# A change to a kernel

A Trainium2 kernel in Tile for eight cores. Each change is traced through the code before it is run; then its result is given, and at the end why.

## The inputs

From the reference program:

~~~python
D_MODEL = 1024
BATCH = 1
SEQ = 512
DEPTH = 2
HEAD_DIM = 64
N_TOK_HEADS = 12
TOK_W = N_TOK_HEADS * HEAD_DIM
N_MEM_HEADS = 4
MEM_W = N_MEM_HEADS * HEAD_DIM
MIX_W = TOK_W + MEM_W
N_MEM = 256
Q_BLOCK = 128
DECAY_LORA = 64
AAA_LORA = 64
GATE_LORA = 128
RWKV_SHIFT_W = 3 * TOK_W + DECAY_LORA + AAA_LORA + GATE_LORA
RWKV_IN_W = RWKV_SHIFT_W + MEM_W
FOX_IN_W = 4 * TOK_W + N_TOK_HEADS + MEM_W
N_EXPERTS = 64
TOP_K = 6
D_EXPERT = 256
D_SHARED = 256
ROUTED_SCALE = 2.5
EXPERT_BLOCK = 128
N_FOX_LAYERS = (DEPTH + 1) // 2
N_RWKV_LAYERS = DEPTH // 2
DEEPNORM_ALPHA = (2 * DEPTH) ** 0.25
DEEPNORM_BETA = (8 * DEPTH) ** -0.25
LN_EPS = 1e-5
GN_EPS = 64e-5
kernel_name = 'hybrid_fox_rwkv7_memxattn_moe_deepnorm'
~~~

The reference program's inputs, by name, type and shape, before any split over the cores:

~~~text
x: bfloat16 [1, 512, 1024]
mem: bfloat16 [1, 256, 1024]
mem_ln_g: bfloat16 [1024]
mem_ln_b: bfloat16 [1024]
w_mem_kv: bfloat16 [1024, 512]
fox_w_in: bfloat16 [1, 1024, 3340]
fox_b_f: bfloat16 [1, 12]
rwkv_w_in: bfloat16 [1, 1024, 2816]
rwkv_mu: bfloat16 [1, 2560]
rwkv_w0: bfloat16 [1, 768]
rwkv_w2: bfloat16 [1, 64, 768]
rwkv_a0: bfloat16 [1, 768]
rwkv_a2: bfloat16 [1, 64, 768]
rwkv_g2: bfloat16 [1, 128, 768]
rwkv_k_k: bfloat16 [1, 768]
rwkv_k_a: bfloat16 [1, 768]
rwkv_r_k: bfloat16 [1, 12, 64]
rwkv_lnx_g: bfloat16 [1, 768]
rwkv_lnx_b: bfloat16 [1, 768]
w_out: bfloat16 [2, 1024, 1024]
ln1_g: bfloat16 [2, 1024]
ln1_b: bfloat16 [2, 1024]
w_router: bfloat16 [2, 1024, 64]
router_bias: bfloat16 [2, 64]
w_exp_gate: bfloat16 [2, 64, 1024, 256]
w_exp_up: bfloat16 [2, 64, 1024, 256]
w_exp_down: bfloat16 [2, 64, 256, 1024]
w_sh_gate: bfloat16 [2, 1024, 256]
w_sh_up: bfloat16 [2, 1024, 256]
w_sh_down: bfloat16 [2, 256, 1024]
ln2_g: bfloat16 [2, 1024]
ln2_b: bfloat16 [2, 1024]
~~~

## The kernel

This version passes the check below. Parts that the changes do not touch are left out, as marked.

~~~python
import numpy as np
from contextlib import ExitStack
from concourse import mybir
import concourse.bass as bass
from concourse.kernels.custom_comms import mesh
F32 = mybir.dt.float32
BF = mybir.dt.bfloat16
AL = mybir.AluOpType
AF = mybir.ActivationFunctionType
AX = mybir.AxisListType
RG = [list(range(8))]
C8 = ("core_a", "core_b", "hbm")
ALPHA = float(4 ** 0.25)
SRC = [0, 2, 3, 4, 6, 7]
SLOTS = 512
W = 96
NE = 8
_DBG = None
def input_shard_spec():
    e = (None, C8, None, None)
    return {
        "w_exp_gate": e, "w_exp_up": e, "w_exp_down": e,
        "mem": (None, C8, None),
    }
class Kern:
    def __init__(self, tc, ins, outs):
        self.tc, self.nc, self.ins, self.out = tc, tc.nc, ins, outs[0]
    def dbg(self, name, ap):
        if _DBG is None:
            return
        t = self.nc.dram_tensor("dbg_" + name, list(ap.shape), ap.dtype)
        self.nc.sync.dma_start(out=t[:], in_=ap)
        _DBG.append("dbg_" + name)
    def pst(self, shape=(128, 512), dt=F32):
        return self.ps.tile(list(shape), dt, name="pst", tag="b")
    def warm(self, n):
        for _ in range(n):
            w = self.pst()
            self.nc.tensor.matmul(w[:], lhsT=self.idb[:], rhs=self.wz[:], start=True, stop=True)
    def consts(self, pe, late):
        nc, p = self.nc, self.per
        g = nc.gpsimd
        def sel(out, in_, pattern, cm, op, fill, base=0):
            g.affine_select(out, in_, pattern=pattern, compare_op=op, fill=fill, base=base, channel_multiplier=cm)
        if not late:
            zf = pe.tile([128, 128], F32, name="zf")
            g.memset(zf[:], 0.0)
            self.idf = p.tile([128, 128], F32, name="idf")
            sel(self.idf[:], zf[:], [[-1, 128]], 1, AL.not_equal, 1.0)
            self.idb = p.tile([128, 128], BF, name="idb")
            nc.vector.tensor_copy(self.idb[:], self.idf[:])
            self.neg = p.tile([128, 128], BF, name="neg")
            sel(self.neg[:], zf[:], [[-1, 128]], 1, AL.is_ge, -1e30)
            self.wz = p.tile([128, 512], BF, name="wz")
            g.memset(self.wz[:], 0.0)
            self.mh = p.tile([128, 1], F32, name="mh")
            nc.vector.memset(self.mh[:], -0.5)
            return
        onef = pe.tile([128, 128], F32, name="onef")
        g.memset(onef[:], 1.0)
        self.U1 = p.tile([128, 128], BF, name="U1")
        sel(self.U1[:], onef[:], [[1, 128]], -1, AL.is_gt, 0.0)
        self.U0 = pe.tile([128, 128], BF, name="U0")
        sel(self.U0[:], onef[:], [[1, 128]], -1, AL.is_ge, 0.0)
        self.L1 = pe.tile([128, 128], BF, name="L1")
        sel(self.L1[:], onef[:], [[-1, 128]], 1, AL.is_gt, 0.0)
        self.oneb = p.tile([128, 128], BF, name="oneb")
        nc.vector.memset(self.oneb[:], 1.0)
        self.iota = p.tile([128, 128], BF, name="iota")
        it32 = pe.tile([128, 128], F32, name="it32")
# ... lines 71 to 73 left out
        for m in (2, 4, 8, 16, 32, 64):
            t0 = pe.tile([128, 128], BF, name="bdt%d" % m)
            sel(t0[:], onef[:], [[-m, 128 // m], [0, m]], 1, AL.is_ge, 0.0)
            t = (p if m == 64 else pe).tile([128, 128], BF, name="bd%d" % m)
# ... lines 78 to 82 left out
        while n < 128:
            t = p.tile([128, 128], BF, name="ll%d" % n)
# ... lines 85 to 89 left out
        self.bob = p.tile([128, 128], BF, name="bob")
        nc.vector.tensor_scalar(self.bob[:], bd[64][:], 1.0 / 64, None, op0=AL.mult)
        self.cen = p.tile([128, 128], BF, name="cen")
        nc.vector.tensor_tensor(self.cen[:], self.idb[:], self.bob[:], op=AL.subtract)
        self.um = p.tile([128, 2, 128], BF, name="um")
        nc.vector.tensor_scalar(self.um[:, 0], self.U1[:], -1.0, None, op0=AL.mult)
        nc.vector.tensor_copy(self.um[:, 1], self.U0[:])
        self.cst = p.tile([128, 2], F32, name="cst")
        nc.vector.memset(self.cst[:, 0:1], float(15 * np.log(2.0)))
        nc.vector.memset(self.cst[:, 1:2], 64e-5)
        self.one8 = p.tile([128, 8], F32, name="one8")
        nc.vector.memset(self.one8[:], 1.0)
        self.slotid = p.tile([128, 4], F32, name="slotid")
        g.iota(self.slotid[:], [[128, 4]], base=0, channel_multiplier=1, allow_small_or_imprecise_dtypes=True)
        self.sel4 = p.tile([128, 4, 64], BF, name="sel4")
        self.selt = p.tile([128, 16], BF, name="selt")
# ... lines 106 to 112 left out
    def layer_norm(self, pool, x, gb, n, out, w=1024):
        nc = self.nc
        st = pool.tile([n, 2, 6], F32, name="lnst", tag="lnst")
        for i in range(2):
            nc.vector.bn_stats(st[:, i], x[:, i * 512:(i + 1) * 512])
        mv = pool.tile([n, 2], F32, name="lnmv", tag="lnmv")
        nc.vector.bn_aggr(mv[:], st[:].rearrange("p a b -> p (a b)"))
        rs = pool.tile([n, 2], F32, name="lnrs", tag="lnrs")
# ... lines 121 to 127 left out
    def load_gb(self, gv, bv, n, name):
        nc = self.nc
        t = self.per.tile([n, 2, 1024], BF, name=name, tag="gb", bufs=2)
        self.gated(t[:, 0], gv.partition_broadcast(n))
        self.gated(t[:, 1], bv.partition_broadcast(n))
        return t
    def build(self):
        tc, nc, ins = self.tc, self.nc, self.ins
# ... lines 136 to 142 left out
        self.xm = self.per.tile([64, 1024], F32, name="xm")
        with tc.sbuf_pool(name="m0", bufs=1) as m0:
            with tc.sbuf_pool(name="mE", bufs=1) as mE:
# ... lines 146 to 150 left out
                self.rwkv_loads()
            with tc.sbuf_pool(name="mL", bufs=1, reuse_waits="tile") as mL:
                self.fox_b(mL)
        self.dbg("xm1", self.xm[:])
# ... lines 155 to 160 left out
    def gated(self, out, in_):
        d = self.nc.sync.dma_start(out=out, in_=in_)
        if len(self.wq) >= 2:
            self.tc.add_manual_dep(d.ins, self.wq[-2].ins.name, mybir.DependencyInfo(mybir.DependencyClass.Sync, mybir.DependencyReason.DATA), reason="load depth")
        self.wq.append(d)
        return d
    def mix0_loads(self, p, pe):
        nc, ins = self.nc, self.ins
        hp = self.hp
        q, a = nc.sync, nc.scalar
        self.xnat = pe.tile([128, 4, 1024], BF, name="xnat")
        xd = ins["x"][0].rearrange("(j p) f -> p j f", p=128)
        w = ins["fox_w_in"][0]
        self.wf = p.tile([128, 8, 4, 128], BF, name="wfox")
        self.mem = pe.tile([32, 1024], BF, name="memx")
        self.memgb = pe.tile([32, 2, 1024], BF, name="memgb")
        self.wkv = pe.tile([128, 8, 512], BF, name="wkv")
        self.wfl = p.tile([128, 8, 64], BF, name="wfl")
        nc.vector.memset(self.wfl[:], 0.0)
        self.bf = p.tile([64, 1], BF, name="bfb")
        nc.vector.memset(self.bf[:], 0.0)
        self.xown = p.tile([64, 1024], BF, name="xown")
        self.wqm = self.per.tile([128, 8, 256], BF, name="wqm", tag="wqm")
        self.wo = self.per.tile([128, 8, 1024], BF, name="wo", tag="wo")
# ... lines 185 to 201 left out
    def load_experts(self, L):
        nc, ins = self.nc, self.ins
        wsh = self.per.tile([128, 8, 2, 256], BF, name="wsh", tag="wsh")
        wsd = self.per.tile([128, 2, 1024], BF, name="wsd", tag="wsd")
        wr = self.per.tile([128, 8, 64], BF, name="wr", tag="wr")
        rb = self.per.tile([64, 64], BF, name="rb", tag="rb")
# ... lines 208 to 217 left out
        for e in range(NE):
            if L == 1 and e == 5:
                self.gb2n = self.load_gb(ins["ln2_g"][1], ins["ln2_b"][1], 64, "gb21")
            wg = self.wp.tile([128, 8, 256], BF, name="wg", tag="wg")
            wu = self.wp.tile([128, 8, 256], BF, name="wu", tag="wu")
            wd = self.wp.tile([128, 2, 1024], BF, name="wd", tag="wd")
# ... lines 224 to 228 left out
    def late_loads(self):
        pass
    def hilo(self, ps, hi, lo):
        nc = self.nc
        nc.scalar.activation(hi, ps, AF.Copy)
        nc.vector.tensor_tensor(lo, ps, hi, op=AL.subtract)
    def mem_kv(self, p):
        nc, tc = self.nc, self.tc
        mf = p.tile([32, 1024], F32, name="memf", tag="memf")
        nc.vector.tensor_copy(mf[:], self.mem[:])
        self.layer_norm(p, mf[:], self.memgb, 32, mf[:])
        mT = p.tile([128, 8, 2, 32], BF, name="mT")
        kts = p.tile([128, 2, 32], F32, name="kts")
        vs = p.tile([32, 256], F32, name="vs")
        self.kTm = self.per.tile([128, 2, 256], F32, name="kTm")
        self.vm = self.per.tile([128, 2, 256], F32, name="vm")
        def one():
            pt = self.pst([128, 8, 32])
            for k in range(8):
                nc.tensor.transpose(pt[:, k], mf[:, k * 128:(k + 1) * 128], self.idf[0:32, 0:32])
            self.hilo(pt[:], mT[:, :, 0], mT[:, :, 1])
# ... lines 250 to 267 left out
    def mem_q(self, p, xTo, hl):
        nc = self.nc
        qT = p.tile([128, 2, 64], F32, name="qTm", tag="qTm")
        for m in range(2):
            pq = self.pst([128, 64 * hl])
            for k in range(8):
                nc.tensor.matmul(pq[:], lhsT=self.wqm[:, k, m * 128:(m + 1) * 128], rhs=xTo[:, k], start=(k == 0), stop=(k == 7))
            nc.scalar.activation(qT[:, m], pq[:, 0:64], AF.Copy, scale=0.125)
            if hl == 2:
                nc.vector.scalar_tensor_tensor(qT[:, m], pq[:, 64:128], 0.125, qT[:, m], op0=AL.mult, op1=AL.add)
        return qT
    def mem_units(self, p, qT, mo):
        nc = self.nc
        def unit(h):
            b = (h % 2) * 64
            d = {}
            def A():
                s = self.pst([64, 256])
                nc.tensor.matmul(s[:], lhsT=qT[b:b + 64, h // 2], rhs=self.kTm[b:b + 64, h // 2], start=True, stop=True)
                nm = p.tile([64, 2], F32, name="mnm", tag="mnm", bufs=3)
                nc.vector.reduce_max(nm[:, 0:1], s[:], axis=AX.X, negate=True)
                pp = p.tile([64, 256], F32, name="mpp", tag="mpp", bufs=2)
                nc.scalar.activation(pp[:], s[:], AF.Exp, bias=nm[:, 0:1], accum_out=nm[:, 1:2])
                d["nm"], d["pp"] = nm, pp
            def C():
                pT = self.pst([128, 2, 64])
                ppv = d["pp"][:].rearrange("q (m j) -> q j m", j=2)
                for j in range(2):
                    nc.tensor.transpose(pT[:, j], ppv[:, j], self.idf[0:64, 0:64])
                d["pTs"] = p.tile([128, 2, 64], F32, name="mpT", tag="mpT", bufs=2)
                nc.vector.tensor_copy(d["pTs"][:], pT[:])
                nc.vector.reciprocal(d["nm"][:, 1:2], d["nm"][:, 1:2])
            def D():
                o = self.pst([64, 64])
                for j in range(2):
                    nc.tensor.matmul(o[:], lhsT=d["pTs"][:, j], rhs=self.vm[:, j, h * 64:(h + 1) * 64], start=(j == 0), stop=(j == 1))
                nc.scalar.activation(mo[:, h * 64:(h + 1) * 64], o[:], AF.Copy, scale=d["nm"][:, 1:2])
            return A, C, D
        return [unit(h) for h in range(4)]
    def mem_out(self, p, mo, nh=2):
        nc = self.nc
        pt = self.pst([128, 2, 64])
        for m in range(2):
            nc.tensor.transpose(pt[:, m], mo[:, m * 128:(m + 1) * 128], self.idf[0:64, 0:64])
        if nh == 1:
            mx = p.tile([128, 2, 64], BF, name="memx_h")
            nc.vector.tensor_copy(mx[:], pt[:])
            return mx
        mx = p.tile([128, 2, 2, 64], BF, name="memx_hl")
        self.hilo(pt[:], mx[:, :, 0], mx[:, :, 1])
        return mx[:].rearrange("p m a t -> p m (a t)")
    def skew(self, us):
        for t in range(len(us) + 2):
            for st in range(3):
                if 0 <= t - st < len(us):
                    us[t - st][st]()
    def send_mix(self, p, mixs, nh=2):
        mr = p.tile([128, 8, 64 * nh], BF, name="mixr")
        src = mixs[:].rearrange("p s a t -> p s (a t)") if nh == 2 else mixs[:]
        mesh.tile_mesh_alltoall_device(self.tc, mr[:], src, replica_groups=RG)
        return mr
    def out_proj(self, p, mr, mx, gb, nh=2, tx="xa"):
        nc = self.nc
        xa = p.tile([64, 1024], F32, name="xa", tag=tx)
        pos = [self.pst([64 * nh, 512]), self.pst([64 * nh, 512])]
        kt = [(mx[:, 0], 6), (mx[:, 1], 7)] + [(mr[:, SRC[i]], i) for i in range(6)]
        for hf in range(2):
            sl = slice(hf * 512, (hf + 1) * 512)
            for i, (l, k) in enumerate(kt):
                nc.tensor.matmul(pos[hf][:], lhsT=l, rhs=self.wo[:, k, sl], start=(i == 0), stop=(i == 7))
            nc.vector.scalar_tensor_tensor(xa[:, sl], self.xm[:, sl], ALPHA, pos[hf][0:64], op0=AL.mult, op1=AL.add)
            if nh == 2:
                nc.vector.tensor_tensor(xa[:, sl], xa[:, sl], pos[hf][64:128], op=AL.add)
        self.layer_norm(p, xa[:], gb, 64, self.xm[:])
    def fox_a(self, p, pe):
        nc = self.nc
        E = mybir.EngineType
        kv1, kv2 = self.mem_kv(pe)
        nc.scalar.preload_act_table_set("natural_log_exp_and_others")
        xT = p.tile([128, 8, 512], BF, name="xT")
        xTo = p.tile([128, 8, 64], BF, name="xTo")
        qa = [p.tile([128, 512], F32, name="qa%d" % h) for h in range(2)]
        ka = [p.tile([128, 512], F32, name="ka%d" % h) for h in range(2)]
# ... lines 351 to 354 left out
        bff = p.tile([64, 1], F32, name="bff")
        nc.vector.tensor_copy(bff[:], self.bf[:])
        nc.gpsimd.tensor_copy(self.xm[:], self.xown[:])
        with self.tc.manual_schedule(engines={E.PE}):
            kv1()
            for j in range(4):
                pt = self.pst([128, 8, 128], BF)
                for k in range(8):
                    nc.tensor.transpose(pt[:, k], self.xnat[:, j, k * 128:(k + 1) * 128], self.idb[:])
                nc.vector.tensor_copy(xT[:, 0:4, j * 128:(j + 1) * 128], pt[:, 0:4])
                nc.scalar.activation(xT[:, 4:8, j * 128:(j + 1) * 128], pt[:, 4:8], AF.Copy)
            kv2()
            pf = self.pst([64, 512])
            for k in range(8):
                nc.tensor.matmul(pf[:], lhsT=self.wfl[:, k], rhs=xT[:, k], start=(k == 0), stop=(k == 7))
            az = pe.tile([64, 512], F32, name="az")
            nc.scalar.activation(az[:], pf[:], AF.Abs, bias=bff[:])
            nc.scalar.activation(az[:], az[:], AF.Exp, scale=-1.0)
            nc.scalar.activation(az[:], az[:], AF.Ln, bias=1.0)
            mz = pe.tile([64, 512], F32, name="mz")
            nc.vector.tensor_scalar(mz[:], pf[:], bff[:], 0.0, op0=AL.add, op1=AL.min)
            nc.vector.tensor_tensor(mz[:], mz[:], az[:], op=AL.subtract)
            nc.vector.memset(az[:], 1.0)
            cc = pe.tile([64, 512], F32, name="cc", tag="memf")
            nc.vector.tensor_tensor_scan(cc[:], az[:], mz[:], 0.0, op0=AL.mult, op1=AL.add)
            for i, (dst, sc) in enumerate(((qa, 0.125), (ka, 1.0))):
                pq = self.pst()
                for k in range(8):
                    nc.tensor.matmul(pq[:], lhsT=self.wf[:, k, i], rhs=xT[:, k], start=(k == 0), stop=(k == 7))
                nc.scalar.activation(dst[0][0:64], pq[0:64], AF.Copy, scale=sc)
                nc.vector.tensor_scalar(dst[1][0:64], pq[64:128], sc, None, op0=AL.mult)
            for h in range(2):
                nc.vector.tensor_scalar(ka[h][64:65], cc[32 * h:32 * h + 1], -1.0, None, op0=AL.mult)
            vn = p.tile([128, 4, 128], F32, name="vn")
            og = p.tile([128, 4, 128], F32, name="og")
            for j in range(4):
                pv = self.pst([128, 256])
                for k in range(8):
                    nc.tensor.matmul(pv[:], lhsT=xT[:, k, j * 128:(j + 1) * 128], rhs=self.wf[:, k, 2:4].rearrange("p a f -> p (a f)"), start=(k == 0), stop=(k == 7))
                nc.vector.tensor_copy(vn[:, j], pv[:, 0:128])
                nc.scalar.activation(og[:, j], pv[:, 128:256], AF.Tanh, scale=0.5)
            nc.vector.tensor_scalar(og[:], og[:], 0.5, 0.5, op0=AL.mult, op1=AL.add)
            pt = self.pst([128, 8, 64], BF)
            for k in range(8):
# ... lines 399 to 401 left out
    def fox_b(self, p):
        nc, tc = self.nc, self.tc
        qa, ka, vn, og, xTo = self.fo
        mixs = p.tile([128, 8, 2, 64], BF, name="mixs")
        oall = p.tile([128, 4, 128], F32, name="oall")
        gb = self.gb10
        def unit(qb, h):
            n = (qb + 1) * 128
            d = {}
            def A():
                s = self.pst()
                nc.tensor.matmul(s[:, 0:n], lhsT=qa[h][:, qb * 128:qb * 128 + 128], rhs=ka[h][:, 0:n], start=True, stop=False)
                nc.tensor.matmul(s[:, n - 128:n], lhsT=self.idb[:], rhs=self.neg[:], start=False, stop=True)
                nm = p.tile([128, 2], F32, name="nm", tag="nm", bufs=4)
                nc.vector.reduce_max(nm[:, 0:1], s[:, 0:n], axis=AX.X, negate=True)
                pp = p.tile([128, 512], F32, name="pp", tag="pp", bufs=2)
                nc.scalar.activation(pp[:, 0:n], s[:, 0:n], AF.Exp, bias=nm[:, 0:1], accum_out=nm[:, 1:2])
                d["nm"], d["pp"] = nm, pp
            def C():
                pT = self.pst()
                for b in range(qb + 1):
                    nc.tensor.transpose(pT[:, b * 128:(b + 1) * 128], d["pp"][:, b * 128:(b + 1) * 128], self.idf[:])
                pTs = p.tile([128, 512], F32, name="pTs", tag="pTs", bufs=3)
                m = (n // 256) * 128
                if m:
                    nc.scalar.activation(pTs[:, 0:m], pT[:, 0:m], AF.Copy)
                nc.vector.tensor_copy(pTs[:, m:n], pT[:, m:n])
                nc.vector.reciprocal(d["nm"][:, 1:2], d["nm"][:, 1:2])
                d["pTs"] = pTs
            def D():
                o = self.pst([128, 64])
                for b in range(qb + 1):
                    nc.tensor.matmul(o[:], lhsT=d["pTs"][:, b * 128:(b + 1) * 128], rhs=vn[:, b, h * 64:(h + 1) * 64], start=(b == 0), stop=(b == qb))
                nc.vector.scalar_tensor_tensor(oall[:, qb, h * 64:(h + 1) * 64], o[:], d["nm"][:, 1:2], og[:, qb, h * 64:(h + 1) * 64], op0=AL.mult, op1=AL.mult)
            def E():
                if h:
                    pt = self.pst([128, 128])
                    nc.tensor.transpose(pt[:], oall[:, qb], self.idf[:])
                    ptv = pt[:].rearrange("p (s t) -> p s t", s=2)
                    self.hilo(ptv, mixs[:, 2 * qb:2 * qb + 2, 0], mixs[:, 2 * qb:2 * qb + 2, 1])
                    if qb == 0:
                        d["mr"] = self.send_mix(p, mixs)
            return A, C, D, E, d
        us = [unit(qb, h) for qb in (3, 2, 1, 0) for h in range(2)]
        E = mybir.EngineType
        with tc.manual_schedule(engines={E.PE, E.Activation, E.DVE}):
            qT = self.mem_q(p, xTo, 1)
            mo = p.tile([64, 256], F32, name="mo", tag="mo")
            mu = self.mem_units(p, qT, mo)
            allu = us + [u + (None, None) for u in mu]
            for t in range(len(allu) + 3):
                for st in range(4):
                    if 0 <= t - st < len(allu) and allu[t - st][st] is not None:
                        allu[t - st][st]()
            mx = self.mem_out(p, mo)
            self.out_proj(p, us[-1][4]["mr"], mx, gb)
    def split_T(self, p, tag):
        nc = self.nc
        xt = p.tile([128, 2, 8, 64], BF, name="xhl", tag=tag)
        pt = self.pst([128, 8, 64])
        for k in range(8):
            nc.tensor.transpose(pt[:, k], self.xm[:, k * 128:(k + 1) * 128], self.idf[0:64, 0:64])
        self.hilo(pt[:], xt[:, 0], xt[:, 1])
        return xt
    def moe(self, L):
        tc, nc, ins = self.tc, self.nc, self.ins
        wsh, wsd, wr, rb = self.wm
        we = self.we
        V, S, T = nc.vector, nc.scalar, nc.tensor
        E = mybir.EngineType
        gb2 = self.gb2
        with tc.sbuf_pool(name="moe%d" % L, bufs=1, reuse_waits="tile") as p:
            xs = p.tile([64, 1024], BF, name="xs")
            S.activation(xs[:], self.xm[:], AF.Copy)
            xa = p.tile([128, 4, 1024], BF, name="xall")
            ga = p.tile([128, 4, 128], BF, name="gall")
            es3 = ExitStack()
            cc = es3.enter_context(tc.collective(replica_groups=RG, shared_outs=[xa[:], ga[:]], sems=2))
            i0 = cc.remote_dma_broadcast_einops(xa[:], xs[:], remote_sem=cc.sems[0], repeat="R (p j) f -> S (R p) j f", sizes=dict(p=16, j=4))
            P = p.tile([128, 4, SLOTS + W], BF, name="P")
            YT = p.tile([128, 8, SLOTS + W], BF, name="YT")
            xt = self.split_T(p, "xhl")
            pl = self.pst([64, 64])
            for k in range(8):
                for v in range(2):
                    T.matmul(pl[:], lhsT=xt[:, v, k], rhs=wr[:, k], start=(k == 0 and v == 0), stop=(k == 7 and v == 1))
            sc = p.tile([64, 64], F32, name="sc")
            S.activation(sc[:], pl[:], AF.Tanh, scale=0.5)
            V.tensor_scalar(sc[:], sc[:], 0.5, 0.5, op0=AL.mult, op1=AL.add)
            sb = p.tile([64, 64], F32, name="sb")
            V.tensor_tensor(sb[:], sc[:], rb[:], op=AL.add)
            m8 = p.tile([64, 8], F32, name="m8")
            V.max(m8[:], sb[:])
            gs1 = p.tile([64, 2], F32, name="gs1")
            V.scalar_tensor_tensor(sc[:], sb[:], m8[:, 5:6], sc[:], op0=AL.is_ge, op1=AL.mult)
# ... lines 497 to 499 left out
            gm = p.tile([64, 128], BF, name="gm")
# ... lines 501 to 505 left out
            es3.close()
            nc.gpsimd.memset(YT[:], 0.0)
            V.memset(P[:], 0.0)
            ph = self.pst([128, 4, 64])
            for m in range(4):
                for k in range(8):
                    T.matmul(ph[:, m], lhsT=wsh[:, k, m // 2, (m % 2) * 128:(m % 2) * 128 + 128], rhs=xt[:, 0, k], start=(k == 0), stop=(k == 7))
            hs0 = p.tile([128, 2, 64], F32, name="hs0")
            S.activation(hs0[:], ph[:, 0:2], AF.Silu)
            hsh = p.tile([128, 2, 64], BF, name="hsh")
            V.tensor_tensor(hsh[:], hs0[:], ph[:, 2:4], op=AL.mult)
            xb = p.tile([64, 1024], F32, name="xb")
            for hf in range(2):
                po = self.pst([64, 512])
                c = slice(hf * 512, (hf + 1) * 512)
                for m in range(2):
                    T.matmul(po[:], lhsT=hsh[:, m], rhs=wsd[:, m, c], start=(m == 0), stop=(m == 1))
                V.scalar_tensor_tensor(xb[:, c], self.xm[:, c], ALPHA, po[:], op0=AL.mult, op1=AL.add)
            pidv = V.partition_id()
            Gh = p.tile([128, 4, 8, 2], BF, name="Gh")
            for v in range(2):
                V.tensor_copy(Gh[:, :, :, v], ga[:, :, bass.ds(pidv * 8 + 64 * v, 8)])
            M = p.tile([128, 4, 8], BF, name="M")
            V.tensor_scalar(M[:], Gh[:, :, :, 0], 0.0, None, op0=AL.is_gt)
            pt = self.pst([128, 8])
            for j in range(4):
                T.matmul(pt[:], lhsT=self.oneb[:], rhs=M[:, j], start=(j == 0), stop=(j == 3))
            pr = self.pst([128, 4, 8])
            T.matmul(pr[:], lhsT=self.U1[:], rhs=M[:], start=True, stop=False)
            for j in range(3):
                T.matmul(pr[:, j + 1:4], lhsT=self.oneb[:], rhs=M[:, j:j + 1].to_broadcast([128, 3 - j, 8]), start=False, stop=(j == 2))
            sb9 = p.tile([128, 9], F32, name="sb9")
            V.memset(sb9[:, 0:1], 0.0)
            V.tensor_tensor_scan(sb9[:, 1:9], self.one8[:], pt[:], 0.0, op0=AL.mult, op1=AL.add)
            oi = p.tile([1, 8], mybir.dt.int32, name="oi")
            V.tensor_scalar(oi[:], sb9[0:1, 1:9], float(SLOTS), None, op0=AL.min)
            _, st = nc.values_load_multi_w_load_instructions(oi[0:1, 0:7], engines=[E.PE, E.DVE, E.Activation], min_val=0, max_val=SLOTS, skip_runtime_bounds_check_because="clamped to SLOTS above")
            off = [0] + list(st)
            ov = p.tile([1, 4], F32, name="ov")
            V.reduce_max(ov[:, 0:1], pt[0:1], axis=AX.X)
            V.tensor_scalar(ov[:, 1:2], sb9[0:1, 8:9], float(SLOTS), None, op0=AL.is_gt)
            fi = p.tile([1, 1], mybir.dt.int32, name="fi")
            V.scalar_tensor_tensor(fi[:], ov[:, 0:1], float(W), ov[:, 1:2], op0=AL.is_gt, op1=AL.max)
            flag = nc.values_load(fi[:], engines=[E.PE, E.DVE, E.Activation, E.Pool], min_val=0, max_val=1, skip_runtime_bounds_check_because="a comparison result")
            rk = p.tile([128, 4, 8], BF, name="rank")
            rf = p.tile([128, 4, 8], F32, name="rankf")
            V.scalar_tensor_tensor(rf[:], pr[:], -999.0, M[:], op0=AL.add, op1=AL.mult)
            V.tensor_scalar(rk[:], rf[:], 999.0, None, op0=AL.add)
            for e in range(NE):
                V.tensor_tensor(P[:, :, bass.ds(off[e], W)], self.iota[:, 0:W].unsqueeze(1).to_broadcast([128, 4, W]), rk[:, :, e:e + 1].to_broadcast([128, 4, W]), op=AL.is_equal)
            XgT = p.tile([128, 8, SLOTS + W], BF, name="XgT")
            V.memset(XgT[:, :, SLOTS:SLOTS + W], 0.0)
            PT = p.tile([128, 4, 4, 128], BF, name="PT")
            y = p.tile([128, 4, 1024], BF, name="y")
            gsl = p.tile([128, 4], F32, name="gsl")
            part = p.tile([128, 4, 1024], BF, name="part", tag="XgT")
            rc = p.tile([128, 4, 1024], BF, name="rc", tag="xall")
            with tc.manual_schedule(engines={E.PE, E.Activation, E.DVE}):
                self.warm(10)
                for k in range(8):
                    pg = self.pst()
                    for j in range(4):
                        T.matmul(pg[:], lhsT=xa[:, j, k * 128:(k + 1) * 128], rhs=P[:, j, 0:SLOTS], start=(j == 0), stop=(j == 3))
                    if k % 2:
                        V.tensor_copy(XgT[:, k, 0:SLOTS], pg[:])
                    else:
                        S.activation(XgT[:, k, 0:SLOTS], pg[:], AF.Copy)
                hts = {}
                def gate_up(e):
                    wg, wu, wd = we[e]
                    pe = self.pst([128, 4, W])
                    for m in range(4):
                        w = (wg, wu)[m // 2]
                        for k in range(8):
                            T.matmul(pe[:, m], lhsT=w[:, k, (m % 2) * 128:(m % 2) * 128 + 128], rhs=XgT[:, k, bass.ds(off[e], W)], start=(k == 0), stop=(k == 7))
                    sg = p.tile([128, 2, W], F32, name="sg", tag="sg", bufs=2)
                    S.activation(sg[:], pe[:, 0:2], AF.Silu)
                    hT = p.tile([128, 2, W], BF, name="hT", tag="hT", bufs=2)
                    V.tensor_tensor(hT[:], sg[:], pe[:, 2:4], op=AL.mult)
                    hts[e] = hT
                def down(e):
                    wd = we[e][2]
                    hT = hts[e]
                    for hf in range(2):
                        py = self.pst([128, 4, W])
                        for b in range(4):
                            for m in range(2):
                                T.matmul(py[:, b], lhsT=wd[:, m, (hf * 4 + b) * 128:(hf * 4 + b) * 128 + 128], rhs=hT[:, m], start=(m == 0), stop=(m == 1))
                        dst = YT[:, hf * 4:hf * 4 + 4, bass.ds(off[e], W)]
                        if hf:
                            V.tensor_copy(dst, py[:])
                        else:
                            S.activation(dst, py[:], AF.Copy)
                def slot_T(s):
                    pp = self.pst([128, 4, 128], BF)
                    for j in range(4):
                        T.transpose(pp[:, j], P[:, j, s * 128:(s + 1) * 128], self.idb[:])
                    V.tensor_copy(PT[:, s], pp[:])
                def slot_gates():
                    pgs = self.pst([128, 4, 8, 2])
                    for s in range(4):
                        for j in range(4):
                            T.matmul(pgs[:, s], lhsT=P[:, j, s * 128:(s + 1) * 128], rhs=Gh[:, j], start=(j == 0), stop=(j == 3))
                    ge = p.tile([128, 4, 9], F32, name="ge")
                    V.tensor_tensor(ge[:], self.slotid[:].unsqueeze(2).to_broadcast([128, 4, 9]), sb9[:].unsqueeze(1).to_broadcast([128, 4, 9]), op=AL.is_ge)
                    mk = p.tile([128, 4, 8], F32, name="mk")
                    V.tensor_tensor(mk[:], ge[:, :, 0:8], ge[:, :, 1:9], op=AL.subtract)
                    gv = p.tile([128, 4, 8, 2], F32, name="gv")
                    V.tensor_tensor(gv[:], pgs[:], mk[:].unsqueeze(3).to_broadcast([128, 4, 8, 2]), op=AL.mult)
                    V.tensor_reduce(gsl[:], gv[:].rearrange("p s e v -> p s (e v)"), axis=AX.X, op=AL.add)
                for e in range(NE):
                    gate_up(e)
                    if e:
                        down(e - 1)
                    if 1 <= e <= 4:
                        slot_T(e - 1)
                    if e == 5:
                        slot_gates()
                down(NE - 1)
                for s in range(4):
                    pp = self.pst([128, 8, 128], BF)
                    for b in range(8):
                        T.transpose(pp[:, b], YT[:, b, s * 128:(s + 1) * 128], self.idb[:])
                    if s % 2:
                        V.tensor_scalar(y[:, s], pp[:].rearrange("p b f -> p (b f)"), gsl[:, s:s + 1], None, op0=AL.mult)
                    else:
                        S.activation(y[:, s], pp[:].rearrange("p b f -> p (b f)"), AF.Copy, scale=gsl[:, s:s + 1])
                self.warm(4)
            with tc.If(flag > 0):
                self.dense(L, p, xa, Gh, XgT, y, PT)
            with tc.manual_schedule(engines={E.PE, E.Activation, E.DVE}):
                for j in range(4):
                    for hf in range(2):
                        po = self.pst()
                        for s in range(4):
                            T.matmul(po[:], lhsT=PT[:, s, j], rhs=y[:, s, hf * 512:(hf + 1) * 512], start=(s == 0), stop=(s == 3))
                        dst = part[:, j, hf * 512:(hf + 1) * 512]
                        if hf:
                            V.tensor_copy(dst, po[:])
                        else:
                            S.activation(dst, po[:], AF.Copy)
            with tc.collective(replica_groups=RG, shared_outs=[rc[:]], sems=2) as cc:
                for c in range(2):
                    inc = cc.remote_dma_broadcast_einops(rc[:, 2 * c:2 * c + 2], part[:, 2 * c:2 * c + 2], remote_sem=cc.sems[c], rearrange="R (S p) j f -> S (R p) j f", sizes=dict(p=16))
                for c in range(2):
                    cc.wait_inc(cc.sems[c], inc, acquire=[rc[:, 2 * c:2 * c + 2]])
            if L == 0:
                self.rwkv_prep()
                self.load_experts(1)
            pos = [self.pst([64, 512]), self.pst([64, 512])]
            for j in range(4):
                for hf in range(2):
                    T.matmul(pos[hf][:], lhsT=self.sel4[:, j], rhs=rc[:, j, hf * 512:(hf + 1) * 512], start=(j == 0), stop=(j == 3))
            for hf in range(2):
                c = slice(hf * 512, (hf + 1) * 512)
                V.tensor_tensor(xb[:, c], xb[:, c], pos[hf][:], op=AL.add)
            if L == 0:
                self.layer_norm(p, xb[:], gb2, 64, self.xm[:])
            else:
                self.final(p, xb, lambda o: self.layer_norm(p, xb[:], gb2, 64, o))
    def dense(self, L, p, xa, Gh, XgT, y, PT):
        nc, ins = self.nc, self.ins
        V, S, T = nc.vector, nc.scalar, nc.tensor
        q = nc.gpsimd
        xT = XgT[:, :, 0:512]
        for j in range(4):
            pt = self.pst([128, 8, 128], BF)
            for k in range(8):
                T.transpose(pt[:, k], xa[:, j, k * 128:(k + 1) * 128], self.idb[:])
            V.tensor_copy(xT[:, :, j * 128:(j + 1) * 128], pt[:])
        gt = p.tile([128, 4, 8], F32, name="gt")
        V.tensor_tensor(gt[:], Gh[:, :, :, 0], Gh[:, :, :, 1], op=AL.add)
        D = p.tile([128, 4, 512], F32, name="D", tag="YT")
        for hf in range(2):
            c = slice(hf * 512, (hf + 1) * 512)
            for e in range(NE):
                sg = p.tile([128, 2, 512], F32, name="dsg", tag="P")
                hT = p.tile([128, 2, 512], BF, name="dh", tag="xs")
                for i, nm in enumerate(("w_exp_gate", "w_exp_up")):
                    w = p.tile([128, 8, 256], BF, name="dw", tag="dw")
                    q.dma_start(out=w[:], in_=ins[nm][L, e].rearrange("(k p) f -> p k f", p=128))
                    for m in range(2):
                        ph = self.pst()
                        for k in range(8):
                            T.matmul(ph[:], lhsT=w[:, k, m * 128:m * 128 + 128], rhs=xT[:, k], start=(k == 0), stop=(k == 7))
                        if i:
                            V.tensor_tensor(hT[:, m], sg[:, m], ph[:], op=AL.mult)
                        else:
                            S.activation(sg[:, m], ph[:], AF.Silu)
                wd = p.tile([128, 2, 512], BF, name="dwd", tag="xhl")
                q.dma_start(out=wd[:], in_=ins["w_exp_down"][L, e].rearrange("(k p) f -> p k f", p=128)[:, :, c])
                for j in range(4):
                    po = self.pst()
                    for m in range(2):
                        T.matmul(po[:], lhsT=hT[:, m, j * 128:(j + 1) * 128], rhs=wd[:, m], start=(m == 0), stop=(m == 1))
                    if e == 0:
                        V.tensor_scalar(D[:, j], po[:], gt[:, j, e:e + 1], None, op0=AL.mult)
                    else:
                        V.scalar_tensor_tensor(D[:, j], po[:], gt[:, j, e:e + 1], D[:, j], op0=AL.mult, op1=AL.add)
            V.tensor_copy(y[:, :, c], D[:])
        V.memset(PT[:], 0.0)
        for j in range(4):
            V.tensor_copy(PT[:, j, j], self.idb[:])
    def rwkv_loads(self):
        nc, ins = self.nc, self.ins
        q = nc.sync
        hp = self.hp
        p = self.per
        w = ins["rwkv_w_in"][0]
        self.rw = p.tile([128, 8, 5, 128], BF, name="rww")
        for i in range(3):
            self.gated(out=self.rw[:, :, i], in_=w[:, bass.ds(hp * 128 + i * 768, 128)].rearrange("(k p) f -> p k f", p=128))
        self.gated(out=self.rw[:, :, 3:5], in_=w[:, 2304:2560].rearrange("(k p) (a f) -> p k a f", p=128, a=2))
        self.wqm1 = p.tile([128, 8, 256], BF, name="wqm1", tag="wqm")
        self.gated(out=self.wqm1[:], in_=w[:, 2560:2816].rearrange("(k p) f -> p k f", p=128))
        self.wo1 = p.tile([128, 8, 1024], BF, name="wo1", tag="wo")
        self.gated(out=self.wo1[:], in_=ins["w_out"][1].rearrange("(k p) f -> p k f", p=128))
        self.prow = p.tile([16, 128], BF, name="prow")
        nc.vector.memset(self.prow[:], 0.0)
        d = bass.ds(hp * 128, 128)
        mu = ins["rwkv_mu"]
        rows = [mu[:, bass.ds(hp * 128 + i * 768, 128)] for i in range(3)] + [mu[:, 2304:2432], mu[:, 2432:2560]]
        rows += [ins[n][:, d] for n in ("rwkv_w0", "rwkv_a0", "rwkv_k_k", "rwkv_k_a")]
        rows += [ins["rwkv_r_k"][0].rearrange("h d -> (h d)").unsqueeze(0)[:, d]]
        rows += [ins[n][:, d] for n in ("rwkv_lnx_g", "rwkv_lnx_b")]
        for i, r in enumerate(rows):
            q.dma_start(out=self.prow[i:i + 1, :], in_=r)
        self.wlo = p.tile([128, 2, 128], BF, name="wlo")
# ... lines 734 to 737 left out
    def rwkv_prep(self):
        nc, p = self.nc, self.per
        V, T = nc.vector, nc.tensor
        pp = self.pst([128, 16], BF)
        T.transpose(pp[:], self.prow[:], self.idb[0:16, 0:16])
        pr = self.pr = p.tile([128, 16], F32, name="pr")
        V.tensor_copy(pr[:], pp[:])
        om = self.om = p.tile([128, 8], F32, name="om")
        V.tensor_scalar(om[:, 0:5], pr[:, 0:5], -1.0, 1.0, op0=AL.mult, op1=AL.add)
        V.tensor_scalar(om[:, 5:7], pr[:, 5:7], 0.5, None, op0=AL.mult)
        V.tensor_scalar(om[:, 7:8], pr[:, 8:9], -1.0, 1.0, op0=AL.mult, op1=AL.add)
        self.rkb = p.tile([128, 128], BF, name="rkb")
        V.tensor_scalar(self.rkb[:], self.bo[:], pr[:, 9:10], None, op0=AL.mult)
        self.rst = p.tile([128, 512], BF, name="rst")
        V.memset(self.rst[:], 1.0)
        V.memset(self.rst[:].rearrange("p (c t) -> p c t", c=4)[:, :, 0:1], 0.0)
    def rwkv(self):
        tc, nc = self.tc, self.nc
        E = mybir.EngineType
        V, S, T, G = nc.vector, nc.scalar, nc.tensor, nc.gpsimd
# ... lines 758 to 760 left out
        with tc.sbuf_pool(name="rw", bufs=1, reuse_waits="tile") as p:
            def b5(nm, dt=BF, tag=None):
                return p.tile([128, 512], dt, name=nm, tag=tag or nm)
            xt = p.tile([128, 8, 64], BF, name="xt")
# ... lines 765 to 769 left out
            X = p.tile([128, 8, 8, 64], BF, name="X2T")
            mesh.tile_mesh_allgather_device(tc, X[:], xt[:], "R p k t -> S p R k t", replica_groups=RG)
            def zeroed(hd):
                t = p.tile([128, 4, 128], BF, name="Ps", tag="Ps%d" % hd, bufs=3)
                G.memset(t[:], 0.0)
                return t
            Ps = {(n, hd): zeroed(hd) for n in (1, 2, 4) for hd in range(2)}
            h = {}
            ar = p.tile([128, 2, 512], BF, name="ar")
            Ab = {(i, hd): p.tile([128, 4, 128], BF, name="Ab%d%d" % (i, hd)) for i in range(2) for hd in range(2)}
            Ak = {(i, hd): p.tile([128, 4, 128], BF, name="Ak%d%d" % (i, hd)) for i in range(2) for hd in range(2)}
            Tm = [p.tile([128, 4, 128], BF, name="Tm%d" % i) for i in range(2)]
            TT = [p.tile([128, 4, 128], BF, name="TT%d" % i) for i in range(2)]
# ... lines 783 to 785 left out
            rz = [p.tile([128, 4, 2, 64], BF, name="rz%d" % i) for i in range(2)]
            hs = [slice(0, 64), slice(64, 128)]
            def proj(i, nm):
                ph = self.pst()
                for k in range(8):
                    T.matmul(ph[:], lhsT=self.rw[:, k, i], rhs=X[:, :, k], start=(k == 0), stop=(k == 7))
                t = h[nm] = b5("h_" + nm, BF if nm in ("wa", "v") else F32)
                S.activation(t[:], ph[:], AF.Copy, scale=om[:, i:i + 1])
                V.scalar_tensor_tensor(t[:, 1:512], ph[:, 0:511], pr[:, i:i + 1], t[:, 1:512], op0=AL.mult, op1=AL.add)
            with tc.manual_schedule(engines={E.PE, E.Activation}):
                qT = self.mem_q(p, xt, 1)
                mo = p.tile([64, 256], F32, name="mo")
                us = self.mem_units(p, qT, mo)
                def mstep(t):
                    for st in range(3):
                        if 0 <= t - st < 4:
                            us[t - st][st]()
# ... lines 803 to 808 left out
                proj(4, "gd")
                sg = b5("sgb")
                S.activation(sg[:], h["gd"][:], AF.Tanh, scale=0.5)
                V.tensor_scalar(sg[:], sg[:], 0.5, 0.5, op0=AL.mult, op1=AL.add)
                pw, pa = self.pst(), self.pst()
                T.matmul(pw[:], lhsT=self.wlo[0:64, 0], rhs=h["wa"][0:64], start=True, stop=True)
# ... lines 815 to 819 left out
                cw = -0.5 * 0.6065306597126334
                V.tensor_scalar(lw[:], lw[:], cw, cw, op0=AL.mult, op1=AL.add)
                lc = b5("lc", F32)
                V.tensor_tensor_scan(lc[:], self.rst[:], lw[:], 0.0, op0=AL.mult, op1=AL.add)
                lcv = lc[:].rearrange(C4, c=4)
                cs = p.tile([128, 4, 4], F32, name="cs")
                V.tensor_copy(cs[:, 0], lcv[:, :, 63])
                V.tensor_copy(cs[:, 1], lcv[:, :, 127])
                V.tensor_tensor(cs[:, 2], cs[:, 1], cs[:, 0], op=AL.subtract)
                V.tensor_scalar(cs[:, 3], cs[:, 0], -1.0, None, op0=AL.mult)
                V.tensor_tensor(lcv, lcv, cs[:, 0].unsqueeze(2).to_broadcast([128, 4, 128]), op=AL.subtract)
                V.tensor_scalar(a[:], a[:], 0.5, 0.5, op0=AL.mult, op1=AL.add)
                mstep(3)
                proj(1, "k")
                kq = b5("kq")
                S.activation(kq[:], h["k"][:], AF.Square, scale=pr[:, 7:8])
                ce = p.tile([128, 4, 4], F32, name="ce")
                S.activation(ce[:], cs[:], AF.Exp)
                Ex = p.tile([128, 4, 130], F32, name="Ex")
# ... lines 839 to 846 left out
                nr = b5("nr", F32, "lw")
                V.tensor_scalar(nr[:], pn[:], 1e-24, None, op0=AL.max)
                nrb = b5("nrb", F32, "h_gd")
                S.activation(nr[:], nr[:], AF.Ln, scale=float(2 ** 30))
                S.activation(nrb[:], nr[:], AF.Exp, scale=-0.5, bias=self.cst[:, 0:1])
                mstep(5)
                mx = self.mem_out(p, mo, 1)
                kk, k2 = b5("kk", F32), b5("k2", F32)
                V.tensor_scalar(kk[:], h["k"][:], pr[:, 7:8], None, op0=AL.mult)
                V.tensor_scalar(k2[:], a[:], pr[:, 8:9], om[:, 7:8], op0=AL.mult, op1=AL.add)
                V.tensor_tensor(k2[:], k2[:], h["k"][:], op=AL.mult)
                proj(2, "v")
                pg = self.pst()
                T.matmul(pg[:], lhsT=self.wlo[:, 1], rhs=sg[:], start=True, stop=True)
                g = b5("g", F32)
                S.activation(g[:], pg[:], AF.Copy)
# ... lines 863 to 866 left out
                V.tensor_tensor(ar[:, 0].rearrange(C4, c=4), kk[:].rearrange(C4, c=4), Ex[:, :, 0:128], op=AL.mult)
                def intra(src, i, dst, dve, only=None):
                    for hd in ((0, 1) if only is None else (only,)):
                        pA = self.pst([128, 4, 128])
                        for c in range(4):
                            cc = slice(c * 128, c * 128 + 128)
                            T.matmul(pA[:, c], lhsT=src[hs[hd], cc], rhs=ar[hs[hd], i, cc], start=True, stop=True)
                        m = self.um[:, i:i + 1].to_broadcast([128, 4, 128])
                        if dve:
                            V.tensor_tensor(dst[i, hd][:], pA[:], m, op=AL.mult)
                        else:
                            S.activation(dst[i, hd][:], pA[:], AF.Copy)
                            G.tensor_tensor(dst[i, hd][:], dst[i, hd][:], m, op=AL.mult)
                def tok(src, dst, sc=1.0):
                    pt = self.pst([128, 4, 128], BF)
                    for c in range(4):
                        T.transpose(pt[:, c], src[:, c * 128:(c + 1) * 128], self.idb[:])
                    return pt
# ... lines 885 to 888 left out
                late = p.tile([128, 8, 512], BF, name="late", tag="X2T")
# ... lines 890 to 895 left out
                def fill(i):
                    if i == 0:
                        intra(kt, 0, Ak, False, 0)
                        pt = tok(ar[:, 0], None)
                        for hd in range(2):
                            S.activation(rz[hd][:, :, 0], pt[:, :, hs[hd]], AF.Copy, scale=-1.0)
# ... lines 902 to 966 left out
                DG = p.tile([128, 3, 128], BF, name="DG")
                GT = p.tile([128, 3, 128], BF, name="GT")
                St, Sm = {}, {}
                def state(c, pS):
                    St[c + 1] = p.tile([128, 128], BF, name="St%d" % c)
                    Sm[c + 1] = p.tile([128, 128], BF, name="Sm%d" % c)
                    if c < 2:
                        V.tensor_tensor(St[c + 1][:], pS[:], self.bo[:], op=AL.mult)
                    V.scalar_tensor_tensor(Sm[c + 1][:], pS[:], ce[:, 0, c + 1:c + 2], self.bo[:], op0=AL.mult, op1=AL.mult)
                def hmm(c, last):
                    pS = self.pst([128, 128])
                    T.matmul(pS[:], lhsT=kN[:, c], rhs=vN[:, c], start=True, stop=False)
                    T.matmul(pS[:], lhsT=bN[:, c], rhs=Q[:, c], start=False, stop=last)
                    return pS
# ... lines 981 to 985 left out
                for c in (1, 2):
                    G.tensor_scalar(DG[:, c], self.idb[:], ce[:, 1, c:c + 1], None, op0=AL.mult)
                    V.scalar_tensor_tensor(GT[:, c], pGs[:, c - 1], ce[:, 0, c:c + 1], self.bo[:], op0=AL.mult, op1=AL.mult)
                pS1, pS2 = hmm(1, False), hmm(2, False)
# ... lines 990 to 1001 left out
                mixs = p.tile([128, 8, 64], BF, name="mixs")
# ... lines 1003 to 1031 left out
    def final(self, p, xb, mv_fn):
        tc, nc = self.tc, self.nc
        xo = p.tile([64, 8, 2, 512], BF, name="xo", tag="xall")
        xf = p.tile([64, 2, 512], BF, name="xf", tag="xs")
        ov = self.out[0].rearrange("(r p) (h f) -> p r h f", p=64, h=2)
        with tc.collective(replica_groups=RG, shared_outs=[xo[:]], sems=2) as cc:
            mv_fn(xf[:].rearrange("p h f -> p (h f)"))
            inc = [cc.remote_dma_broadcast_einops(xo[:, :, h], xf[:, h], remote_sem=cc.sems[h], repeat="R p f -> S p R f") for h in range(2)]
            for h in range(2):
                cc.wait_inc(cc.sems[h], inc[h], acquire=[xo[:, :, h]])
        for h in range(2):
            nc.sync.dma_start(out=ov[:, :, h], in_=xo[:, :, h])
def kernel(tc, ins, outs):
    with ExitStack() as es:
        k = Kern(tc, ins, outs)
        k.es = es
        k.build()
~~~

## The check

Each version is built for the chip and then run in the instruction-level simulator with its race detector on. The run must end, and the outputs must be finite and agree with the reference within bounds. A version can fail by a data race, a semaphore race, a deadlock, NaN or inf, wrong values, a read of memory that it has not written, or a refusal by the build. The simulator fills memory that was never written with NaN and refuses most reads of bytes that still belong to an earlier tile. Tile gives a tile its slot at its first write; tiles of one tag take their slots in the order in which the code first writes them, while other ready work may be reordered; a deadlock over slots is found when the kernel is built.

## Change 1, to the kernel above

~~~diff
--- before.py
+++ after.py
@@ -545,8 +545,8 @@
             V.reduce_max(ov[:, 0:1], pt[0:1], axis=AX.X)
             V.tensor_scalar(ov[:, 1:2], sb9[0:1, 8:9], float(SLOTS), None, op0=AL.is_gt)
             fi = p.tile([1, 1], mybir.dt.int32, name="fi")
-            V.scalar_tensor_tensor(fi[:], ov[:, 0:1], float(W), ov[:, 1:2], op0=AL.is_gt, op1=AL.max)
-            flag = nc.values_load(fi[:], engines=[E.PE, E.DVE, E.Activation, E.Pool], min_val=0, max_val=1, skip_runtime_bounds_check_because="a comparison result")
+            V.scalar_tensor_tensor(fi[:], ov[:, 0:1], 70.0, ov[:, 1:2], op0=AL.is_gt, op1=AL.max)
+            flag = nc.values_load(fi[:], engines=[E.PE, E.DVE, E.Activation, E.Pool, E.SP], min_val=0, max_val=1, skip_runtime_bounds_check_because="a comparison result")
             rk = p.tile([128, 4, 8], BF, name="rank")
             rf = p.tile([128, 4, 8], F32, name="rankf")
             V.scalar_tensor_tensor(rf[:], pr[:], -999.0, M[:], op0=AL.add, op1=AL.mult)
@@ -558,8 +558,6 @@
             PT = p.tile([128, 4, 4, 128], BF, name="PT")
             y = p.tile([128, 4, 1024], BF, name="y")
             gsl = p.tile([128, 4], F32, name="gsl")
-            part = p.tile([128, 4, 1024], BF, name="part", tag="XgT")
-            rc = p.tile([128, 4, 1024], BF, name="rc", tag="xall")
             with tc.manual_schedule(engines={E.PE, E.Activation, E.DVE}):
                 self.warm(10)
                 for k in range(8):
@@ -633,6 +631,8 @@
                 self.warm(4)
             with tc.If(flag > 0):
                 self.dense(L, p, xa, Gh, XgT, y, PT)
+            part = p.tile([128, 4, 1024], BF, name="part", tag="XgT")
+            rc = p.tile([128, 4, 1024], BF, name="rc", tag="xall")
             with tc.manual_schedule(engines={E.PE, E.Activation, E.DVE}):
                 for j in range(4):
                     for hf in range(2):
@@ -673,17 +673,20 @@
             for k in range(8):
                 T.transpose(pt[:, k], xa[:, j, k * 128:(k + 1) * 128], self.idb[:])
             V.tensor_copy(xT[:, :, j * 128:(j + 1) * 128], pt[:])
-        gt = p.tile([128, 4, 8], F32, name="gt")
-        V.tensor_tensor(gt[:], Gh[:, :, :, 0], Gh[:, :, :, 1], op=AL.add)
+        gt = p.tile([128, 8, 4], F32, name="gt")
+        V.tensor_tensor(gt[:], Gh[:, :, :, 0].rearrange("p j e -> p e j"), Gh[:, :, :, 1].rearrange("p j e -> p e j"), op=AL.add)
         D = p.tile([128, 4, 512], F32, name="D", tag="YT")
         for hf in range(2):
             c = slice(hf * 512, (hf + 1) * 512)
-            for e in range(NE):
+            V.memset(D[:], 0.0)
+            with self.tc.For_i(0, NE) as e:
                 sg = p.tile([128, 2, 512], F32, name="dsg", tag="P")
                 hT = p.tile([128, 2, 512], BF, name="dh", tag="xs")
+                ge = p.tile([128, 4], F32, name="dge")
+                V.tensor_copy(ge[:], gt[:, bass.ds(e, 1)])
                 for i, nm in enumerate(("w_exp_gate", "w_exp_up")):
                     w = p.tile([128, 8, 256], BF, name="dw", tag="dw")
-                    q.dma_start(out=w[:], in_=ins[nm][L, e].rearrange("(k p) f -> p k f", p=128))
+                    q.dma_start(out=w[:], in_=ins[nm][L][bass.ds(e, 1)].rearrange("o (k p) f -> p (o k) f", p=128))
                     for m in range(2):
                         ph = self.pst()
                         for k in range(8):
@@ -692,16 +695,13 @@
                             V.tensor_tensor(hT[:, m], sg[:, m], ph[:], op=AL.mult)
                         else:
                             S.activation(sg[:, m], ph[:], AF.Silu)
-                wd = p.tile([128, 2, 512], BF, name="dwd", tag="xhl")
-                q.dma_start(out=wd[:], in_=ins["w_exp_down"][L, e].rearrange("(k p) f -> p k f", p=128)[:, :, c])
+                wd = p.tile([128, 2, 512], BF, name="dwd")
+                q.dma_start(out=wd[:], in_=ins["w_exp_down"][L][bass.ds(e, 1)].rearrange("o (k p) f -> p (o k) f", p=128)[:, :, c])
                 for j in range(4):
                     po = self.pst()
                     for m in range(2):
-                        T.matmul(po[:], lhsT=hT[:, m, j * 128:(j + 1) * 128], rhs=wd[:, m], start=(m == 0), stop=(m == 1))
-                    if e == 0:
-                        V.tensor_scalar(D[:, j], po[:], gt[:, j, e:e + 1], None, op0=AL.mult)
-                    else:
-                        V.scalar_tensor_tensor(D[:, j], po[:], gt[:, j, e:e + 1], D[:, j], op0=AL.mult, op1=AL.add)
+                        T.matmul(po[:], lhsT=hT[:, m, j * 128:j * 128 + 128], rhs=wd[:, m], start=(m == 0), stop=(m == 1))
+                    V.scalar_tensor_tensor(D[:, j], po[:], ge[:, j:j + 1], D[:, j], op0=AL.mult, op1=AL.add)
             V.tensor_copy(y[:, :, c], D[:])
         V.memset(PT[:], 0.0)
         for j in range(4):
~~~

### Trace

1. Hunks in order.
 - Hunk 1: `fi` compares the largest count with 70.0 instead of `float(W)` = 96. `flag` is also loaded on E.SP.
 - Hunks 2 and 3: the `tile()` calls of `part` (tag XgT) and `rc` (tag xall) move below the If.
 - Hunk 4: `gt` becomes [128, 8, 4]. `D` (tag YT) is zeroed for each `hf`. The Python loop over `e` becomes `self.tc.For_i(0, NE)`. New tile `ge` [128, 4] F32 has tag dge. Weight DMAs index with `bass.ds(e, 1)`.
 - Hunk 5: `wd` leaves tag xhl for its own tag. The two-way accumulate becomes one `scalar_tensor_tensor`.

2. Threshold. Does a lower limit give wrong routing? The sparse path is exact while each count is at most W = 96 and the sum is at most SLOTS = 512. Flag 0 now means a count of at most 70, so it is inside that range. Flag 1 means `dense`, which rewrites `y` and `PT` in full. With counts 71 to 96 both paths are valid, so only the frequency changes. The expected count is 512·6/64 = 48, so `dense` may well run on some cores. Its body must therefore be right, not merely buildable.

3. Engines of the branch. `For_i` has a back edge that is an all-engine barrier with drains and semaphore resets. If an engine skipped the If while others looped, the barrier would hang. The flag's list is now PE, DVE, Activation, Pool and SP: all five engines. All five read the same `fi`, so all take the same side. The question of an SP left outside closes on `E.Pool, E.SP]`.

4. Can SP be stuck ahead of the If? SP's earlier work is gated weight loads, which wait on slots and on load `wq[-2]`. For L = 0 those include `rwkv_loads` and the expert loads; `load_experts(1)` is called after the If. The wg, wu and wd slots are freed by `gate_up` and `down`, which are written before the If; the wqm and wo slots by the first mixing layer. No printed SP wait needs something after the If. The bodies of `load_experts` and `rwkv_loads` are partly left out, so this rests on the printed lines.

5. Cross-core. One core may run `dense` while another does not. The `i0` collective closes at `es3.close()` before the If, and the next one opens after it. A fast core would wait in the collective on `rc` until the slow one reaches it. No remote traffic is opened inside the branch.

6. Moved tiles. `part` shares XgT's slot and `rc` shares xa's. A slot is given at first write. The first write of `part` is the copy after the If, and that of `rc` is in the collective after the If. Both come after `dense` reads `xT` and `xa`, as the old order of writes had it. Moving the `tile()` calls changes no slot order.

7. Loop values. `gt[:, e, j]` = Gh hi + lo for token block j, since both inputs are rearranged to "p e j" with shape [128, 8, 4]. VectorE reads strided bf16 from SBUF, which is legal.
 - Trip e = 0: `ge` = gt[:, 0, 0:4], and D = 0 + po·ge.
 - Trip 4: D adds expert 4's product.
 - Trip 7 is the last, since NE = 8.
 - Then `V.tensor_copy(y[:, :, c], D[:])`.
 For hf = 1, `V.memset(D[:], 0.0)` follows that copy on DVE with a tracked dependence, so the first half is not added into the second. The sum equals the old one.

8. Does D survive the trips? It is written before the loop and read and written in it. It is allocated outside the loop under tag YT: 4·512·4 = 8192 B against YT's 8·608·2 = 9728 B. The YT reads by `slot`-loop transposes precede the If. No tile made in the loop carries tag YT.

9. Tiles made in the loop.
 - `sg` has tag P: 4096 B against 4864 B.
 - `hT` has tag xs: 2048 B against 2048 B.
 - `w` has tag dw: 4096 B, written twice per trip.
 - `ge` is 16 B and `wd` 2048 B.
 With one buffer, `w` for up waits for the 16 gate matmuls, which are already written ahead of it. That is no cycle. Each tile is fully written before it is read: `w` and `wd` by DMA, both halves `m` of `sg` and `hT` by the m loop, `ge` by the copy. Between trips the barrier closes reuse.

10. DMA addresses. `ins[nm][L][bass.ds(e, 1)]` is [1, 1024, 256]. Under "o (k p) f -> p (o k) f", k steps 128·256 = 32768 and o steps 262144 = 8·32768, so (o k) merges to 8. For down, k steps 131072 and o steps 2·131072, giving [128, 2, 1024], sliced by `c` to [128, 2, 512]. Both match their tiles. The shard spec puts eight experts on a core per layer, so e stays in 0..7. Source and tile are both used as bf16 with no cast in the old code, and the GpSimd queue is unchanged.

11. Operand shapes. `V.tensor_copy(ge[:], gt[:, bass.ds(e, 1)])` has out [128, 4] and in [128, 1, 4]. Element counts agree (4 per partition, step 1), and a size-1 dimension adds no address step. Would the builder insist on equal rank? No printed line states such a check; the passing `T.matmul(ph[:], ..., rhs=X[:, :, k])` pairs [128, 512] with [128, 8, 64], though for another instruction. This stays the main open risk. `ge[:, j:j + 1]` is a [P, 1] F32 scalar, legal for VectorE by the Trainium skill's VectorE page.

12. PSUM. `po` and `ph` are one bank each from the rotating tag b. The only PSUM tensor input of the new accumulate is `po[:]`; `D` is in SBUF, so the PSUM page's limit of one PSUM tensor input holds. `start=(m == 0)` still opens each group.

13. Space. The pool grows by about 2 KiB (dwd) and a padded 16 B tile. The total cannot be formed from the printed lines.

14. Weighing. No ordering, value or slot fault was found. The riskiest new access is the runtime-indexed loop within the If; it is closed by the flag being loaded on all five engines and by D's memset before each loop. The remaining doubt is a builder refusal over the rank of `ge`'s copy or over space. The forecast is a pass.

Verdict before the run: it passes the check (chance of passing: 66 in 100).

### Result

The version passed the check.

## Why change 1 passed

A near version deadlocked:

~~~text
concourse.bass_interp.DeadlockException: Deadlock detected!
Tile D1_1733 (needed by I-1735, InstMemset from kernel.py::680) is waiting for a slot of tag 'xall' of pool 'moe0' (bufs=1); all of that tag's slots are held by xall_897.
If the tiles on a line above must be live at the same time, raise bufs= for their tag or give some of them another tag.
Core 0, ins I-1736, BassTileLoopBlock from kernel.py::681 deadlocked waiting for instruction I-1735, InstMemset from kernel.py::680 to complete in instruction I-1736
Core 0, ins I-1832, InstTensorCopy from kernel.py::707 deadlocked waiting for instruction I-1801, InstTensorScalarPtr from kernel.py::705 to complete in instruction I-1832
[cut]
~~~

From that version to this one (the hunks that bear on the fault; one other is left out):

~~~diff
--- before.py
+++ after.py
@@ -676,34 +676,32 @@
         gt = p.tile([128, 8, 4], F32, name="gt")
         V.tensor_tensor(gt[:], Gh[:, :, :, 0].rearrange("p j e -> p e j"), Gh[:, :, :, 1].rearrange("p j e -> p e j"), op=AL.add)
-        D = [p.tile([128, 4, 512], F32, name="D%d" % i, tag=t) for i, t in enumerate(("YT", "xall"))]
-        for d in D:
-            V.memset(d[:], 0.0)
-        with self.tc.For_i(0, NE) as e:
-            sg = p.tile([128, 2, 512], F32, name="dsg", tag="P")
-            hT = p.tile([128, 2, 512], BF, name="dh", tag="xs")
-            ge = p.tile([128, 4], F32, name="dge")
-            V.tensor_copy(ge[:], gt[:, bass.ds(e, 1)])
-            for i, nm in enumerate(("w_exp_gate", "w_exp_up")):
-                w = p.tile([128, 8, 256], BF, name="dw", tag="dw")
-                q.dma_start(out=w[:], in_=ins[nm][L][bass.ds(e, 1)].rearrange("o (k p) f -> p (o k) f", p=128))
-                for m in range(2):
-                    ph = self.pst()
-                    for k in range(8):
-                        T.matmul(ph[:], lhsT=w[:, k, m * 128:m * 128 + 128], rhs=xT[:, k], start=(k == 0), stop=(k == 7))
-                    if i:
-                        V.tensor_tensor(hT[:, m], sg[:, m], ph[:], op=AL.mult)
-                    else:
-                        S.activation(sg[:, m], ph[:], AF.Silu)
-            for hf in range(2):
-                c = slice(hf * 512, (hf + 1) * 512)
-                wd = p.tile([128, 2, 512], BF, name="dwd", tag="xhl")
+        D = p.tile([128, 4, 512], F32, name="D", tag="YT")
+        for hf in range(2):
+            c = slice(hf * 512, (hf + 1) * 512)
+            V.memset(D[:], 0.0)
+            with self.tc.For_i(0, NE) as e:
+                sg = p.tile([128, 2, 512], F32, name="dsg", tag="P")
+                hT = p.tile([128, 2, 512], BF, name="dh", tag="xs")
+                ge = p.tile([128, 4], F32, name="dge")
+                V.tensor_copy(ge[:], gt[:, bass.ds(e, 1)])
+                for i, nm in enumerate(("w_exp_gate", "w_exp_up")):
+                    w = p.tile([128, 8, 256], BF, name="dw", tag="dw")
+                    q.dma_start(out=w[:], in_=ins[nm][L][bass.ds(e, 1)].rearrange("o (k p) f -> p (o k) f", p=128))
+                    for m in range(2):
+                        ph = self.pst()
+                        for k in range(8):
+                            T.matmul(ph[:], lhsT=w[:, k, m * 128:m * 128 + 128], rhs=xT[:, k], start=(k == 0), stop=(k == 7))
+                        if i:
+                            V.tensor_tensor(hT[:, m], sg[:, m], ph[:], op=AL.mult)
+                        else:
+                            S.activation(sg[:, m], ph[:], AF.Silu)
+                wd = p.tile([128, 2, 512], BF, name="dwd")
                 q.dma_start(out=wd[:], in_=ins["w_exp_down"][L][bass.ds(e, 1)].rearrange("o (k p) f -> p (o k) f", p=128)[:, :, c])
                 for j in range(4):
                     po = self.pst()
                     for m in range(2):
-                        T.matmul(po[:], lhsT=hT[:, m, j * 128:(j + 1) * 128], rhs=wd[:, m], start=(m == 0), stop=(m == 1))
-                    V.scalar_tensor_tensor(D[hf][:, j], po[:], ge[:, j:j + 1], D[hf][:, j], op0=AL.mult, op1=AL.add)
-        for hf in range(2):
-            V.tensor_copy(y[:, :, hf * 512:(hf + 1) * 512], D[hf][:])
+                        T.matmul(po[:], lhsT=hT[:, m, j * 128:j * 128 + 128], rhs=wd[:, m], start=(m == 0), stop=(m == 1))
+                    V.scalar_tensor_tensor(D[:, j], po[:], ge[:, j:j + 1], D[:, j], op0=AL.mult, op1=AL.add)
+            V.tensor_copy(y[:, :, c], D[:])
         V.memset(PT[:], 0.0)
         for j in range(4):
~~~

The easiest place to break was the slot of the accumulators in `dense`. The line that keeps it right is `D = p.tile([128, 4, 512], F32, name="D", tag="YT")`, zeroed and reused once per `hf`. The holder of YT is last read by the transposes of `YT[:, b, ...]` written before `with tc.If(flag > 0):`, so its slot can be free when the arm opens.

The near version kept both halves live, the second as D1 under "xall". That tag has one slot, held by `xa`, and `xa` is read inside the arm by `T.transpose(pt[:, k], xa[:, j, ...])`. The message says D1's memset waits for a slot "held by xall_897" and the loop block waits for that memset. Likely the release of `xa`, a tile made outside the If and read inside it, falls only after the whole block, which cannot end without D1. The rule inferred from the message plus the code: a tile first written in an arm should not take the only slot of an outer tile which that arm reads, even where those reads are written first.

`sg` (P) and `hT` (xs) pass because the printed readers of `P` and `xs` stand before the If. The added `E.SP` and the own tag of `wd` are not in the message; their need is not run.

On a chip. No chip run of this version is shown, and a pass in the simulator leaves that open.

The trace in hindsight. Step 8 decided it: "The YT reads by `slot`-loop transposes precede the If" is why `D` can find its slot free. The near version's first half was under YT too; what separates the two is that no tile of the arm here takes xall. One sentence of step 4 is too wide: SP's earlier work is not all gated, since the `prow` rows in `rwkv_loads` go out by plain `q.dma_start`; they fill a tile first made there, so nothing printed makes them wait on the If. Recounted: 9728, 8192, 4864, 4096 and 2048 bytes, the 16 gate matmuls, and 48 expected tokens all hold.

Step 9 gave sizes for tags P and xs but did not ask where their earlier holders are last read; those printed readers do precede the If, so the gap is harmless. Step 14 put the main risk in engines and the builder rather than in slots. The pass settles for the checker the rank doubt of step 11 and the space doubt of step 13. Step 4 rested on left-out lines, step 5 partly on a guess about collective timing: `cc.wait_inc` itself holds no engine, and on the receiving side it is the later reads of `rc`, by the `sel4` matmuls, that wait for the count.

To carry over. When a tile written inside a Tile If borrows the tag of a tile made outside it, with one slot, check that every read and write of the outer tile is written before the If; an access inside the same arm can keep the slot held and deadlock the build.
